# A change to a kernel

A Trainium2 kernel in raw Bass. Each change is traced through the code before it is run; then its result is given, and at the end why.

## The inputs

From the reference program:

~~~python
D_MODEL = 1024
BATCH = 1
SEQ = 256
DEPTH = 1
GRID_W = 64
CTX_LEN = 256
HG_HEADS = 4
HG_DK = 128
HG_DV = 128
GLA_HEADS = 4
GLA_DK = 64
GLA_DV = 128
GLA_GATE_RANK = 16
GLA_GATE_NORM = 16.0
HG_KW = HG_HEADS * HG_DK
HG_VW = HG_HEADS * HG_DV
GLA_KW = GLA_HEADS * GLA_DK
GLA_VW = GLA_HEADS * GLA_DV
D_MIX = HG_VW + GLA_VW
CHUNK = 64
PEER_HEADS = 8
PEER_NKEYS = 128
PEER_EXPERTS = PEER_NKEYS * PEER_NKEYS
PEER_DQ = 256
PEER_TOPK = 16
PEER_BLOCK = 128
ALPHA = (2.0 * DEPTH) ** 0.25
BETA = (8.0 * DEPTH) ** -0.25
EPS = 1e-6
LB_FLOOR = 1e-30
IN_SPLITS = (HG_KW, HG_KW, HG_KW, HG_VW, HG_VW, GLA_KW, GLA_KW, GLA_VW, GLA_VW, GLA_GATE_RANK, GLA_GATE_RANK)
D_IN = sum(IN_SPLITS)
IN_SPLIT_POINTS = [int(p) for p in np.cumsum(IN_SPLITS)[:-1]]
DEPTH_2 = 2
Q_BLOCK = 128
D_MIX_2 = D_MODEL
LRU_WIDTH = D_MIX_2 // 2
LRU_BLOCKS = 8
LRU_BLOCK_W = LRU_WIDTH // LRU_BLOCKS
CONV_W = 4
RG_C = 8.0
ATTN_WIDTH = D_MIX_2 - LRU_WIDTH
DIFF_HEADS = 4
DIFF_DH = DIFF_VDIM // 2
def setup_inputs(seed=0):
    out = dict(first_inputs(seed))
    for name, value in second_inputs(seed + 1).items():
        if name != "x":
            out[name + "_2"] = value
    return out
def setup_inputs(seed=0):
    import zlib
    import numpy as np
    out = dict(_drawn_inputs(seed))
    spreads = {}
    factors = {'ctx': 3.005,
     'c_ctx': 3.117,
     'b_ada': 3.127,
     'b_gk': 8.0,
     'hg_norm': 8.0,
     'gla_norm': 8.0,
     'ln1_g_2': 3.965,
     'ln2_g_2': 2.983,
     'gate_a_b_2': 8.0,
     'gate_x_b_2': 8.0,
     'lam_q1_2': 8.0,
     'lam_k1_2': 4.793,
     'lam_k2_2': 3.232,
     'subln_g_2': 8.0,
     'final_g_2': 2.889}
    for name, (base, spread) in spreads.items():
        noise = np.random.default_rng([zlib.crc32(name.encode()), seed]).standard_normal(out[name].shape)
        drawn = base * np.exp(spread * noise) if base else spread * noise
        out[name] = __import__('jax').numpy.asarray(drawn.astype(out[name].dtype))
    for name, factor in factors.items():
        out[name] = (out[name] * factor).astype(out[name].dtype)
    return out
~~~

## The kernel

This version passes the check below. Parts that the changes do not touch are left out, as marked.

~~~python
import math
from contextlib import ExitStack
import numpy as np
import concourse.bass as bass
from concourse import mybir
F32 = mybir.dt.float32
F32R = mybir.dt.float32r
I32 = mybir.dt.int32
U32 = mybir.dt.uint32
ALU = mybir.AluOpType
ACT = mybir.ActivationFunctionType
AX = mybir.AxisListType
P = 128
D = 1024
C = D // P
N = 256
NC = 256
L = N + NC
# ... lines 19 to 38 left out
FT = D_FF // P
# ... lines 40 to 44 left out
DH = 64
# ... lines 46 to 53 left out
    at, out = 0, {}
# ... lines 55 to 62 left out
        self.sem = sem
        self.base = 0
    def at(self, k):
        return self.base + k
# ... lines 67 to 75 left out
class Core:
    def __init__(self, nc, ctx):
# ... lines 78 to 81 left out
        self.bank = [ctx.enter_context(nc.psum_tensor(f"bank{i}", [P, 512], F32)) for i in range(8)]
        self.slot = [ctx.enter_context(nc.sbuf_tensor(f"slot{u}", [P, C, P], F32)) for u in range(U)]
        self.landed = [self.count(f"tile_landed_{u}") for u in range(U)]
# ... lines 85 to 87 left out
    def sb(self, ctx, name, shape, dt=F32):
        return ctx.enter_context(self.nc.sbuf_tensor(name, shape, dt))
# ... lines 90 to 108 left out
    used, free = core.tiles_used, core.bank_free
# ... lines 110 to 142 left out
        self.high, self.low = (core.sb(ctx, f"{name}_{part}", [P, C, n], F32R) for part in ("high", "low"))
        self.made = False
class Halver:
    def __init__(self, core, ctx, name):
        self.core = core
        self.tile_hi, self.tile_lo = (core.sb(ctx, f"{name}_tile_{part}", [P, 2, C, P], F32R) for part in ("high", "low"))
        self.hi_ready, self.lo_ready, self.hi_used, self.moving_split, self.low_split = (
            core.count(n) for n in ("tile_high_ready", "tile_low_ready", "tile_high_used", "moving_high", "moving_low"))
# ... lines 151 to 154 left out
        core, u = self.core, place % U
# ... lines 156 to 159 left out
    def lower(self, dve, place, i):
        core, slot = self.core, self.core.slot[place % U]
# ... lines 162 to 167 left out
        core, nc, skip = self.core, self.core.nc, not (opens and closes)
# ... lines 169 to 196 left out
    used, free = core.tiles_used, core.bank_free
# ... lines 198 to 257 left out
def norm_in(core, x, n, out, centre, groups, xc, sq, work):
    nc = core.nc
    mean_ready, centred, squared = core.count("mean_ready"), core.count("centred"), core.count("squared")
    var_ready, std_ready = core.count("var_ready"), core.count("std_ready")
# ... lines 262 to 315 left out
    shifted.passed(sum(C for g in groups if g[3] is not None))
def kernel_program(nc, a):
    with ExitStack() as ctx:
        core = Core(nc, ctx)
        vec = core.sb(ctx, "vec", [P, NVEC])
        const = core.sb(ctx, "const", [P, 4, P])
        core.avg = core.sb(ctx, "avg", [P, P])
        core.avg_head = core.sb(ctx, "avg_head", [P, P])
        core.zeros = core.sb(ctx, "zeros", [P, P])
        core.vcols = lambda name: vec[:, COLS[name][0]:COLS[name][0] + COLS[name][1]]
        core.col = lambda name, j: vec[:, COLS[name][0] + j:COLS[name][0] + j + 1]
        core.ident = const[:, 0, :]
        core.rot = const[:, 1, :]
        core.iota = const[:, 2, :]
        core.before = const[:, 3, :]
        core.x1 = core.sb(ctx, "x1", [P, C, N])
        core.mod = core.sb(ctx, "mod", [P, 48, 2])
        core.mod2 = core.sb(ctx, "mod2", [P, DEPTH_2 * 48, 1])
        core.c2s = core.sb(ctx, "c2s", [P, C, 1])
        core.gain = core.sb(ctx, "gain", [P, DEPTH_2, 2, C])
        core.rate = core.sb(ctx, "lru_rate", [P, DEPTH_2, 2, 4])
        first_mixer(core, a, vec, const)
        retrieval(core, a)
        core.h = core.sb(ctx, "h", [P, C, N])
# ... lines 340 to 348 left out
def front(core, ctx, a, vec, const):
# ... lines 350 to 353 left out
    high, low, tile_hi, tile_lo = 0, 16, 32, 40
    Z, LA, ZT, K, Q, H, LAT, MASK, ACC, SMALL = 48, 72, 96, 114, 138, 144, 160, 168, 172, 176
    V = tile_hi
    def at(name, kb, shape, dt=F32):
        return nc.alloc_sbuf_tensor_at(name, shape, dt, offset=arena + int(kb * KB))
    h_hi, h_lo = at("mixer_h_high", high, [P, C, L], F32R), at("mixer_h_low", low, [P, C, L], F32R)
    w_hi, w_lo = at("mixer_tile_high", tile_hi, [P, 2, C, P], F32R), at("mixer_tile_low", tile_lo, [P, 2, C, P], F32R)
# ... lines 361 to 366 left out
    mask = at("mask", MASK, [P, LEVELS + 1, P], I32)
    lb = at("lb_cols", SMALL, [P, 48])
    cs = at("cs", SMALL + 0.25, [P, C, 2])
    end = at("end", SMALL + 0.375, [P, 2, 3, 6])
    sums = at("head_sums", SMALL + 0.5625, [P, 4, 4])
    roots = at("head_roots", SMALL + 0.6875, [P, 4, 4])
    x = at("x", K, [P, C, L])
# ... lines 374 to 387 stand in the diff
    soft_t = [at("gate_soft_0", ZT, [P, 2, 4, N]), at("gate_soft_1", ZT + 8, [P, 2, 4, N]), at("gate_soft_2", LAT, [P, 2, 2, 2 * N])]
    keep_t = at("keep", ZT, [P, 6 * N])
    kd = at("decayed_keys", ZT, [P, 2, 3, 6, P])
    df, db, ql, kl = (at(name, LA + 6 * k, [P, 6, N]) for k, name in enumerate(("level_forward", "level_backward", "ql", "kl")))
# ... lines 392 to 402 left out
    HALVED = 12
# ... lines 404 to 410 left out
    S = core.count
    filled, vec_landed, const_landed, x_landed, parts_landed, gk2_zero = (S(n) for n in (
# ... lines 413 to 419 stand in the diff
        "vector_silu", "mean_ready", "centred", "squared", "var_ready", "std_ready", "opening_root", "normalised", "mod_columns_made", "mod_added"))
    turned = S("h_by_columns_made")
    h_made, h_high, h_low = S("h_made"), S("moving_high"), S("moving_low")
# ... lines 423 to 429 stand in the diff
        "gate_abs", "gate_exp", "softplus_ready", "log_sigmoid_ready", "key_log_ready", "gate_excess_abs", "keys_ready", "gate_clamped",
        "gate_excess_exp", "excess_ready", "la_made", "gla_scaled"))
    keep_made, summed = S("keep_filled"), S("sums_ready")
    kd_exp, kd_made, kd_turned, kt_made, ends = (S(n) for n in (
        "end_decays_ready", "decayed_keys", "keys_turned", "turned_keys_ready", "end_decays"))
    gaps, gaps_b, factors, sided, made, kept = (S(n) for n in (
        "level_gaps_forward", "level_gaps_backward", "level_factors", "level_sided", "level_products", "level_kept"))
    grown, stepped = S("growth_ready"), S("states_stepped")
# ... lines 438 to 457 left out
    with nc.Block() as block:
        @block.sync
        def _(sp):
            sp.dma_start(vec[:], a["vec"]).then_inc(vec_landed.sem, 16)
            sp.dma_start(x[:, 0:4, :], a["x"][:, 0:4, :]).then_inc(x_landed.sem, 16)
            sp.dma_start(x[:, 4:8, :], a["x"][:, 4:8, :]).then_inc(x_landed_2.sem, 16)
            for t in range(4):
                sp.dma_start(first_ada[t][:], a["w_ada"][t]).then_inc(ada_landed[0].sem, 16)
            sp.dma_start(const[:, 0:3, :], a["const"][0:3].rearrange("b p n -> p b n")).then_inc(const_landed.sem, 16)
            sp.dma_start(const[:, 3, :], a["const"][3 + EXPERTS]).then_inc(const_landed.sem, 16)
            for t in range(4, 16):
                sp.dma_start(first_ada[t][:], a["w_ada"][t]).then_inc(ada_landed[t // 4].sem, 16)
# ... lines 470 to 472 left out
            sp.wait_ge(gk2_zero.sem, 1)
# ... lines 474 to 483 stand in the diff
                if n < SLOTS + HALVED:
                    sp.wait_ge(lo_ready.sem, n - SLOTS + 1)
# ... lines 486 to 494 stand in the diff
                if n == 15:
                    for i in range(EARLY_LAST):
                        last_load(i)
                if n == 29:
                    sp.wait_ge(kept.sem, 4 * (LEVELS + 1))
                    for i in range(EARLY_LAST, C):
# ... lines 501 to 507 left out
        def _(act):
            def tile_high(n):
                u = n % SLOTS
                act.wait_ge(core.landed[u].sem, 16 * (n // SLOTS + 1))
                if n >= 2:
                    act.wait_ge(hi_used.sem, n - 1)
                    act.wait_ge(lo_ready.sem, n - 1)
                nc.scalar.activation(w_hi[:, n % 2], core.slot[u][:], ACT.Copy).then_inc(hi_ready.sem, 1)
            def absolute(g):
                if g < 2:
                    act.wait_ge(emptied.sem, 4 * g + 4)
                    nc.scalar.activation(soft_t[g][:], hg(z, g), ACT.Abs).then_inc(g_abs.sem, 1)
                else:
                    act.wait_ge(zg_made.sem, 4)
# ... lines 522 to 541 left out
            def empty(n):
# ... lines 543 to 561 left out
                ins.then_inc(emptied.sem, 1)
# ... lines 563 to 587 left out
            nc.scalar.activation(cs[:].rearrange("p c n -> p (c n)"), core.vcols("c"), ACT.Silu).then_inc(silued.sem, 1)
            nc.scalar.activation(core.c2s[:].rearrange("p c n -> p (c n)"), core.vcols("c_2"), ACT.Silu).then_inc(silued.sem, 1)
            act.wait_ge(bound.sem, 1)
            nc.scalar.activation(lbe, lbt, ACT.Exp).then_inc(lb_a.sem, 1)
            act.wait_ge(bound.sem, 2)
            nc.scalar.activation(log_lb, lbt, ACT.Ln, scale=2.0 ** 60).then_inc(lb_a.sem, 1)
            nc.scalar.activation(log_1mlb, lbv, ACT.Ln, scale=-1.0, bias=one).then_inc(lb_a.sem, 1)
# ... lines 595 to 609 stand in the diff
                for j, (lo, hi) in ((1, (0, NC)), (0, (NC, L))):
                    nc.scalar.activation(h_hi[:, c, lo:hi], x[:, c, lo:hi], ACT.Identity, bias=core.mod[:, c, j:j + 1],
                                         scale=core.mod[:, 8 + c, j:j + 1]).then_inc(h_high.sem, 1)
            for n in range(8):
                tile_high(n + 2)
# ... lines 615 to 618 left out
            exponent(0)
            exponent(1)
# ... lines 621 to 626 stand in the diff
            empty(9)
            excess_and_keys(1)
# ... lines 629 to 639 left out
            nc.scalar.activation(as_grid(h_cols[:]), swap_grid(h[:, :, NC:L]), ACT.Copy).then_inc(turned.sem, 1)
# ... lines 641 to 662 left out
            act.wait_ge(emptied.sem, T)
# ... lines 664 to 672 left out
        def _(dve):
            def tile_low(n):
                if n >= 2:
                    dve.wait_ge(used.sem, n - 1)
                dve.wait_ge(hi_ready.sem, n + 1)
                nc.vector.tensor_tensor(w_lo[:, n % 2], core.slot[n % SLOTS][:], w_hi[:, n % 2].bitcast(F32), ALU.subtract).then_inc(lo_ready.sem, 1)
# ... lines 679 to 686 stand in the diff
                    tile = last_ada[c]
                if c == 0:
                    if j >= 2:
                        dve.wait_ge(later_column.sem, j - 1 if j == 2 else j)
                    nc.vector.tensor_scalar(acc_d[j], tile[:], cs[:, c, 0:1], None, ALU.mult).then_inc(later_used.sem, 1)
                else:
                    dve.wait_ge(later_used.sem, t)
                    nc.vector.scalar_tensor_tensor(acc_d[j], tile[:], cs[:, c, 0:1], acc_d[j], ALU.mult, ALU.add).then_inc(later_used.sem, 1)
            def later_mod(j, k):
                dve.wait_ge(later_column.sem, j + k)
                nc.vector.tensor_tensor(core.mod[:, 16 + 8 * j:16 + 8 * (j + k), 0], core.bank[3 if j < 3 else 7][:, 8 * j:8 * (j + k)],
                                        core.vcols("b_ada")[:, 16 + 8 * j:16 + 8 * (j + k)], ALU.add).then_inc(later_added.sem, 1)
# ... lines 699 to 751 left out
            def step(i, d):
# ... lines 753 to 758 left out
                if i == 0:
                    nc.vector.tensor_copy(after[:, 0:4, :], core.bank[4 + 2 * d][:, :].rearrange("p (t n) -> p t n", n=P)).then_inc(stepped.sem, 1)
                    for r in range(2):
                        rows = slice(64 * r, 64 * r + 64)
                        nc.vector.tensor_copy(after[rows, 4:6, :], y[rows, :].rearrange("p (j n) -> p j n", j=2)[:, :, 128 * r:128 * r + 128])\
                            .then_inc(stepped.sem, 1)
                else:
# ... lines 766 to 770 left out
                    for rows, t, new in parts:
                        nc.vector.scalar_tensor_tensor(after[rows, t, :], before[rows, t, :], end[rows, d, i, t:t + 1], new, ALU.mult, ALU.add)\
                            .then_inc(stepped.sem, 1)
# ... lines 774 to 779 stand in the diff
            dve.wait_ge(vec_landed.sem, 16)
            bounds = Steps(dve, lb_v)
            bounds.then(nc.vector.tensor_tensor(lbv, core.vcols("lb"), core.vcols("lb"), ALU.subtract))
            nc.vector.tensor_copy(lbt, lbv).then_inc(bound.sem, 1)
            dve.wait_ge(lb_a.sem, 1)
# ... lines 785 to 787 left out
            bounds.then(nc.vector.tensor_scalar(lbv, lbv, 0.0, 1.0 - 1e-6, ALU.max, ALU.min))
            nc.vector.tensor_scalar(lbt, lbv, LB_FLOOR, None, ALU.max).then_inc(bound.sem, 1)
# ... lines 790 to 813 stand in the diff
                .then_inc(modded.sem, 1)
            dve.wait_ge(modded.sem, 1)
# ... lines 816 to 818 left out
            for c in range(C + 1):
                if c < C:
                    for j, (lo, hi) in ((1, (0, NC)), (0, (NC, L))):
                        nc.vector.tensor_scalar(h[:, c, lo:hi], x[:, c, lo:hi], core.mod[:, 8 + c, j:j + 1], core.mod[:, c, j:j + 1], ALU.mult, ALU.add)\
                            .then_inc(h_made.sem, 1)
                if c > 0:
                    dve.wait_ge(h_high.sem, 2 * c)
                    dve.wait_ge(h_made.sem, 2 * c)
                    nc.vector.tensor_tensor(h_lo[:, c - 1, :], h[:, c - 1, :], h_hi[:, c - 1, :].bitcast(F32), ALU.subtract).then_inc(h_low.sem, 1)
            tile_low(1)
            for n in range(8):
                tile_low(n + 2)
                for t in range(3 * n, 3 * n + 3):
                    later(t)
            later_mod(0, 2)
            dve.wait_ge(rank_ready.sem, 1)
            nc.vector.tensor_copy(rank[:, 0:NC], core.bank[2][0:32, 0:NC]).then_inc(rank_spread.sem, 1)
            nc.vector.tensor_copy(as_grid(rank[:, NC:L].rearrange("p (o n) -> p o n", o=1)),
                                  swap_grid(core.bank[2][0:32, NC:L].rearrange("p (o n) -> p o n", o=1))).then_inc(rank_spread.sem, 1)
            tile_low(10)
            dve.wait_ge(later_used.sem, 24)
            log_sigmoid(0)
            log_sigmoid(1)
            tile_low(11)
            for d in range(2):
                for j in range(2):
                    dve.wait_ge(gated.sem, 2 * d + j + 1)
                    nc.vector.tensor_scalar(z[:, :, 6 * d + 4 + j, :], core.bank[4 + 2 * d + j][:, :].rearrange("p (s n) -> p s n", s=2),
                                            core.col("b_gk", 2 * d + j), None, ALU.add).then_inc(zg_made.sem, 1)
            clamp(0)
            clamp(1)
            later_mod(2, 1)
            dve.wait_ge(later_added.sem, 2)
            nc.vector.tensor_scalar(core.mod[:, 32:40, 0], core.mod[:, 32:40, 0], 1.0, None, ALU.add).then_inc(later_added.sem, 1)
            log_gate(0)
# ... lines 854 to 866 left out
            dve.wait_ge(emptied.sem, 10)
# ... lines 868 to 893 left out
            dve.wait_ge(later_used.sem, 32)
# ... lines 895 to 900 left out
            for g in range(4):
# ... lines 902 to 906 left out
                else:
                    for r in range(2):
                        head = 2 * g + r
                        nc.vector.scalar_tensor_tensor(swap_grid(mix[:, head:head + 1, :]), as_grid(src[:, r:r + 1, :]), core.col("gla_norm", 0),
# ... lines 911 to 928 stand in the diff
                if j == 2:
                    pe.wait_ge(later_added.sem, 1)
                for m in range(C):
                    k = 8 * j + m
                    last = nc.tensor.matmul(core.bank[3 if j < 3 else 7][:, k:k + 1], acc_d[j][:, m * P:m * P + P], one, start=True, stop=True)
                last.then_inc(later_column.sem, 1)
# ... lines 935 to 951 stand in the diff
                pe.wait_ge(core.landed[u].sem, 16 * (n // SLOTS + 1))
                pe.wait_ge(emptied.sem, n - 2 if n < 24 else n - 1)
                if w < 24:
                    for c in range(C):
                        last = nc.tensor.matmul(bank[:, 0:N], core.slot[u][:, c, :], h[:, c, NC:L], start=(c == 0), stop=(c == C - 1))
# ... lines 957 to 964 left out
            def turn_keys(k):
# ... lines 966 to 971 left out
                else:
                    pe.wait_ge(emptied.sem, 22)
# ... lines 974 to 976 left out
            def level(k):
# ... lines 978 to 980 left out
                else:
                    pe.wait_ge(zg_made.sem, 4)
# ... lines 983 to 991 left out
            def grow(i, d):
                s, c = met[d][i]
                tt = 2 * s + c
                if i == 0 and d == 0:
                    pe.wait_ge(kt_made.sem, 12)
                    pe.wait_ge(emptied.sem, 24)
# ... lines 998 to 1002 left out
                for j in range(2):
                    last = nc.tensor.matmul(core.bank[5 + 2 * d][:, 256 * j:256 * j + 256], kd[:, d, i, 4 + j, :], v_b[:, tt, 256 * j:256 * j + 256],
# ... lines 1005 to 1040 stand in the diff
            last.then_inc(rank_ready.sem, 1)
            tile(8)
            pe.wait_ge(rank_spread.sem, 2)
# ... lines 1044 to 1052 stand in the diff
                level(l)
                whole_tile(19 + l)
            for k in range(6):
                turn_keys(k)
# ... lines 1057 to 1072 left out
            for g in OUTPUTS:
                if g == 0:
                    pe.wait_ge(emptied.sem, T)
# ... lines 1076 to 1087 left out
            for k in range(4):
# ... lines 1089 to 1091 left out
                for r in range(2):
                    for c in range(2):
                        head = 2 * k + r
                        g, j = (c, head) if head < 4 else (2 + head % 2, 2 * c + (head - 4) // 2)
                        last = nc.tensor.transpose(core.bank[4 + k][:, r * N + c * P:r * N + c * P + P], normed[:, g, j, :], core.ident)
                last.then_inc(o_turned.sem, 1)
    for u in range(SLOTS):
        core.landed[u].passed(16 * len(range(u, T, SLOTS)))
# ... lines 1100 to 1109 stand in the diff
                 (grown, 6), (stepped, 38), (q_decay, 2), (q_ready, 2), (o_made, 4), (o_squared, 4), (o_rooted, 1), (o_recip, 1),
                 (o_normed, 4), (o_turned, 4), (mixed, 6), (sg_made, 1)))
class CentredParts:
    def __init__(self, core, ctx_sb, name, x, out, gain, shift, banks):
        self.core, self.x, self.out, self.gain, self.shift = core, x, out, gain, shift
# ... lines 1115 to 1117 left out
        self.mean_ready, self.centred, self.squared, self.var_ready, self.std_ready, self.inverted, self.scaled, self.shifted = (
            core.count(f"{name}_{part}") for part in ("mean_ready", "centre_done", "square_done", "var_done", "std_done", "inverse_done", "scale_done", "shift_done"))
    def tensor_mean(self, pe, c):
        ins = self.core.nc.tensor.matmul(self.mean, self.core.avg[:], self.x[:, c, :], start=(c == 0), stop=(c == C - 1))
        if c == C - 1:
            ins.then_inc(self.mean_ready.sem, 1)
    def tensor_var(self, pe):
        for c in range(C):
            pe.wait_ge(self.squared.sem, self.squared.at(c + 1))
            last = self.core.nc.tensor.matmul(self.var, self.core.avg[:], self.sq[:, c, :], start=(c == 0), stop=(c == C - 1))
        last.then_inc(self.var_ready.sem, 1)
    def vector(self, dve):
        nc = self.core.nc
        dve.wait_ge(self.mean_ready.sem, self.mean_ready.at(1))
# ... lines 1132 to 1140 left out
    def scalar(self, act):
        nc = self.core.nc
        for c in range(C):
            act.wait_ge(self.centred.sem, self.centred.at(c + 1))
            nc.scalar.activation(self.sq[:, c, :], self.xc[:, c, :], ACT.Square).then_inc(self.squared.sem, 1)
        act.wait_ge(self.var_ready.sem, self.var_ready.at(1))
# ... lines 1147 to 1154 left out
def mixer_to_query(core, a, mix, h, within, halver, split, qt):
# ... lines 1156 to 1166 left out
    loaded, late_loaded, doubled, used, added = core.count("residual_loaded"), core.count("late_out_loaded"), core.count("residual_scaled"), core.tiles_used, core.count("residual_gated")
# ... lines 1168 to 1175 left out
    with nc.Block() as block:
# ... lines 1177 to 1190 left out
        def _(pe):
# ... lines 1192 to 1194 left out
            def project_two():
# ... lines 1196 to 1199 left out
                for c in range(C):
                    pe.wait_ge(halver.low_split.sem, halver.low_split.at(c + 1))
                    for u in range(2):
# ... lines 1203 to 1205 left out
                        low = nc.tensor.matmul(out, halver.tile_lo[:, u, c, :], split.high[:, c, :], start=False, stop=(c == C - 1))
# ... lines 1207 to 1262 left out
        def _(dve):
# ... lines 1264 to 1266 left out
            def low(c):
# ... lines 1268 to 1352 left out
    at, names = 0, {}
    sets = []
    for tt in range(2):
        at = next(places)
# ... lines 1357 to 1366 left out
        core.count(x) for x in ("keys_loaded", "keys_scored", "choose_vector_steps", "choice_exp", "choice_ready",
                                "choice_turned", "choice_kept", "scores_kept"))
    used, geled = core.tiles_used, core.count("early_gelu")
# ... lines 1370 to 1518 left out
    used, geled = core.tiles_used, core.count("early_gelu")
# ... lines 1520 to 1621 left out
def experts(core, ctx, a, weights, split, side, early):
# ... lines 1623 to 1629 left out
    used = core.tiles_used
# ... lines 1631 to 1635 left out
    S = DEPTH_2 * 6
# ... lines 1637 to 1646 left out
    with nc.Block() as block:
# ... lines 1648 to 1691 left out
        def _(pe):
# ... lines 1693 to 1724 left out
            def rows_in(j):
                full = {t // C: (t // 3, t % 3) for t in range(C - 1, 3 * THREES, C)}
                rows = [None, None]
# ... lines 1728 to 1932 left out
        self.core, self.x, self.out, self.gain, self.shift, self.var = core, x, out, gain, shift, bank[:, 0:N]
        self.sq = core.sb(ctx, f"{name}_squares", [P, C, N])
        self.std, self.rstd = (core.sb(ctx, f"{name}_{part}", [P, N]) for part in ("std", "rstd"))
        self.squared, self.var_ready, self.std_ready, self.inverted, self.scaled, self.shifted = (core.count(f"{kind}_{part}") for kind in (name.rsplit("_", 1)[0],) for part in (
            "squared", "var_ready", "std_ready", "inverted", "scaled", "shifted"))
# ... lines 1938 to 1967 left out
        self.core, self.x, self.first, self.gate, self.products = core, x, first, gate, products
# ... lines 1969 to 1982 left out
        self.core, self.x, self.first = core, x, first
        self.by_token = room[:, 0:2 * D // N, :].rearrange("p (t k) n -> p t (k n)", t=2)
        self.kept_0, self.kept_1, self.turned, self.joined, self.mean_ready, self.centred, self.squared, self.var_ready = (core.count(n) for n in (
            "retrieved_kept_0", "retrieved_kept_1", "retrieved_turned", "retrieved_joined", "retrieved_mean", "retrieved_centred",
            "retrieved_squared", "retrieved_variance"))
# ... lines 1988 to 1993 left out
        core, nc = self.core, self.core.nc
# ... lines 1995 to 2013 left out
        core, nc, x = self.core, self.core.nc, self.x
# ... lines 2015 to 2041 left out
        core, nc = self.core, self.core.nc
# ... lines 2043 to 2050 left out
        core, nc, x = self.core, self.core.nc, self.x
# ... lines 2052 to 2075 left out
        self.core, self.a, self.cos, self.sin, self.hide, self.lam = core, a, cos, sin, hide, lam
# ... lines 2077 to 2083 left out
        a, sem = self.a, self.loaded.sem
# ... lines 2085 to 2131 left out
def mix_layer(core, ctx, a, l, x, mods, cos, sin, hide, lam, next_tiles, router):
# ... lines 2133 to 2165 left out
    used = core.tiles_used
# ... lines 2167 to 2170 left out
    with nc.Block() as block:
# ... lines 2172 to 2188 left out
        def _(pe):
            def tile(n):
                w, u, bank = ORDER[n], n % U, core.bank[n % 2]
                pe.wait_ge(core.landed[u].sem, core.landed[u].at(16 * (n // U + 1)))
                if n >= 2:
                    pe.wait_ge(emptied.sem, emptied.at(n - 1))
                if w < 16:
                    for c in range(C):
                        if n == 0:
                            pe.wait_ge(first.shifted.sem, first.shifted.at(c + 1))
                        last = nc.tensor.matmul(bank[:, 0:N], core.slot[u][:, c, :], h[:, c, :], start=(c == 0), stop=(c == C - 1))
                else:
                    for tt in range(2):
                        for c in range(C):
                            last = nc.tensor.matmul(bank[:, tt * P:tt * P + P], h[:, c, tt * P:tt * P + P], core.slot[u][:, c, :],
                                                    start=(c == 0), stop=(c == C - 1))
                last.then_inc(used.sem, 1)
# ... lines 2206 to 2219 left out
            def scores(g):
# ... lines 2221 to 2225 left out
                for c in range(2):
                    rows = slice(DH * c, DH * c + DH)
# ... lines 2228 to 2494 left out
def feed_forward(core, ctx, gu, down, next_tiles):
# ... lines 2496 to 2502 left out
    used, free = core.tiles_used, core.pair_free
    silued, ready, own = core.count("ffn_silu"), core.count("ffn_hidden"), core.count("ffn_vector_steps")
# ... lines 2505 to 2586 left out
def routed_feed_forward(core, ctx, a, x, gate):
# ... lines 2588 to 2604 left out
    M = P
# ... lines 2606 to 2615 left out
    NB = 3
    w_hi = [sb(f"wide_high{i}", [P, 4, 512], F32R) for i in range(NB)]
    w_lo = [sb(f"wide_low{i}", [P, 4, 512], F32R) for i in range(NB)]
# ... lines 2619 to 2621 left out
    h_hi, h_lo = sb("moe_hid_high", [P, FT, M], F32R), sb("moe_hid_low", [P, FT, M], F32R)
# ... lines 2623 to 2627 left out
    hi_ready, lo_ready, used = core.count("wide_high_ready"), core.count("wide_low_ready"), core.count("wide_used")
    silued, hid_made, turned, hid_high, hid_ready = (core.count(n) for n in (
        "moe_silu", "moe_hidden", "moe_hidden_turned", "moe_hidden_high", "moe_hidden_low"))
    picks, gathered, x_high, x_ready, backs, y_made, y_kept, y_split, scattered, added, columns, pick_turned = (core.count(n) for n in (
# ... lines 2632 to 3008 left out
        at, n = COLS[name]
# ... lines 3010 to 3037 left out
    at = np.cumsum([0, 512, 512, 512, 512, 512, 256, 256, 512, 512, 16, 16])
# ... lines 3039 to 3078 left out
~~~

## The check

Each version is built for the chip and then run in the instruction-level simulator with its race detector on. The run must end, and the outputs must be finite and agree with the reference within bounds. A version can fail by a data race, a semaphore race, a deadlock, NaN or inf, wrong values, a read of memory that it has not written, or a refusal by the build. The simulator fills memory that was never written with NaN and refuses most reads of bytes that still belong to an earlier tile. The race detector takes semaphore waits and drains, with what follows from them, as order. Queue order serves between TensorE's matmuls and transposes, except in the row-tile case below; on another engine it does not order a compute instruction's write after an earlier compute instruction's read, whatever the distance. It also counts as data races, when nothing orders them, two engines on one PSUM bank and 32-partition quadrant, reads included; two matmuls from different row tiles of one tiling mode into one bank and quadrant; and two Pool instructions in which different Q7 cores both read or both write the same 16 partitions, the cores being counted from each operand's start partition. A wait on an engine's compute instruction covers its earlier compute instructions. Most reads of SBUF or PSUM bytes last written under another tensor's name are refused, padding included.

## Change 1, to the kernel above

~~~diff
--- before.py
+++ after.py
@@ -374,14 +374,15 @@
     h = at("h_mixer", H, [P, C, L])
     dev = at("deviation", Q, [P, 2, L])
     first_ada = [at(f"ada_first_{t}", Z + 4 * t, [P, D]) for t in range(16)]
-    later_ada = [at(f"ada_later_{t}", LA + 4 * t, [P, D]) for t in range(6)]
+    RING = 12
+    later_ada = [at(f"ada_later_{t}", (LA if t < 6 else K - 24) + 4 * t, [P, D]) for t in range(RING)]
     last_ada = [at(f"ada_last_{t}", kb, [P, D]) for t, kb in enumerate((low + 2, low + 6, low + 10, K + 8, K + 12, K + 16, K + 20, MASK))]
     EARLY_LAST = 3
     acc_even, acc_odd = at("mod_rows_0", ACC, [P, D])[:], core.slot[3][:].rearrange("p c m -> p (c m)")
     acc_d = [acc_even, acc_odd, acc_even, acc_even]
-    x_sums = at("x_sums", ACC, [P, 2, L])
-    sq_sums = core.slot[3][:].rearrange("p c m -> p (c m)").rearrange("p (k n) -> p k n", k=2)
-    mod_rows = at("mod_first_rows", low, [2, 2, D])
+    cs_wide = at("cs_wide", MASK, [P, C, 32])
+    strip_sum = at("strip_sum", SMALL + 0.875, [P, 2])
+    mod_rows = at("mod_first_rows", low, [P, 2, D])
     rank_w = at("rank_w", LAT, [P, C, 32])
     gk2 = at("gk2", LAT + 1, [32, 2, 256])
     rank = at("rank", LAT + 3, [32, L])
@@ -413,7 +414,7 @@
         "front_filled", "vec_landed", "const_landed", "x_landed", "mixer_parts_landed", "rank_weights_cleared"))
     x_landed_2 = S("x_landed_2")
     ada_landed = [S(f"ada_first_landed_{g}") for g in range(4)]
-    later_landed = [S(f"ada_later_landed_{g}") for g in range(6)]
+    later_landed = [S(f"ada_later_landed_{g}") for g in range(RING)]
     last_landed = [S("ada_last_landed_early"), S("ada_last_landed_late")]
     mask_landed = S("mask_landed")
     silued, mean_ready, centred, squared, var_ready, std_ready, rooted, normal, column, modded = (S(n) for n in (
@@ -423,7 +424,7 @@
     hi_ready, lo_ready, hi_used, used, emptied = (S(n) for n in (
         "front_tile_high", "front_tile_low", "front_high_used", "front_tiles_used", "front_tiles_emptied"))
     later_used, later_column, later_added = (S(n) for n in ("ada_later_used", "mod_later_columns", "mod_later_added"))
-    x_summed, sq_summed, ada_used, rows_kept = S("x_summed"), S("squares_summed"), S("ada_first_used"), S("mod_rows_kept")
+    cs_cleared, cs_widened, strips, ada_used, rows_kept = S("cs_wide_cleared"), S("cs_widened"), S("strip_sum_made"), S("ada_first_used"), S("mod_rows_kept")
     rank_ready, rank_spread, gated, zg_made = (S(n) for n in ("rank_ready", "rank_spread", "gate_inputs", "gate_inputs_kept"))
     bound, lb_a, lb_v = S("bounds_ready"), S("bounds_scalar_steps"), S("bounds_vector_steps")
     g_abs, g_exp, g_soft, g_ls, g_diff, g_gap, keyed, g_low, e_exp, e_log, la_made, landed_g = (S(n) for n in (
@@ -474,10 +475,10 @@
             for d in range(2):
                 sp.dma_start(gk2[16 * d:16 * d + 16, d, :], a["w_gk2"][:, d, :]).then_inc(parts_landed.sem, 16)
             def later_load(t):
-                sp.dma_start(later_ada[t % 6][:], a["w_ada"][16 + t]).then_inc(later_landed[t % 6].sem, 16)
+                sp.dma_start(later_ada[t % RING][:], a["w_ada"][16 + t]).then_inc(later_landed[t % RING].sem, 16)
             def last_load(i):
                 sp.dma_start(last_ada[i][:], a["w_ada"][40 + i]).then_inc(last_landed[i >= EARLY_LAST].sem, 16)
-            sp.wait_ge(ada_used.sem, 12)
+            sp.wait_ge(ada_used.sem, 3)
             for t in range(6):
                 later_load(t)
             for n in range(SLOTS, T):
@@ -486,9 +487,13 @@
                 else:
                     sp.wait_ge(used.sem, n - SLOTS + 1)
                 core.load_tile(sp, n % SLOTS, a["w_in"][TILES[n]])
-                if n < 9:
+                if n == 4:
+                    sp.wait_ge(h_low.sem, C)
+                    for t in range(6, RING):
+                        later_load(t)
+                if 5 <= n < 9:
                     for t in range(3 * n - 3, 3 * n):
-                        sp.wait_ge(later_used.sem, t - 5)
+                        sp.wait_ge(later_used.sem, t - RING + 1)
                         later_load(t)
                 if n == 12:
                     sp.dma_start(mask[:], a["mask"].rearrange("l p n -> p l n")).then_inc(mask_landed.sem, 16)
@@ -595,15 +600,15 @@
             for c in range(C):
                 act.wait_ge(centred.sem, c + 1)
                 nc.scalar.activation(h[:, c, :], x[:, c, :], ACT.Square).then_inc(squared.sem, 1)
-            tile_high(0)
-            act.wait_ge(ada_used.sem, C)
-            for k in range(2):
-                nc.scalar.activation(mod_rows[:, 0, 512 * k:512 * k + 512], core.bank[k][0:2, :], ACT.Copy).then_inc(rows_kept.sem, 1)
             act.wait_ge(var_ready.sem, 1)
             nc.scalar.activation(dev[:, 0, :], core.bank[5][:, :], ACT.Sqrt, bias=core.col("eps", 0)).then_inc(std_ready.sem, 1)
+            act.wait_ge(ada_used.sem, 2)
+            for k in range(2):
+                nc.scalar.activation(mod_rows[:, 0, 512 * k:512 * k + 512], core.bank[k][:, :], ACT.Copy).then_inc(rows_kept.sem, 1)
+            act.wait_ge(ada_used.sem, 4)
+            nc.scalar.activation(mod_rows[:, 1, 0:512], core.bank[2][:, :], ACT.Copy).then_inc(rows_kept.sem, 1)
+            tile_high(0)
             tile_high(1)
-            act.wait_ge(ada_used.sem, 2 * C)
-            nc.scalar.activation(mod_rows[:, 1, 0:512], core.bank[2][0:2, :], ACT.Copy).then_inc(rows_kept.sem, 1)
             act.wait_ge(modded.sem, 2)
             for c in range(C):
                 act.wait_ge(normal.sem, c + 1)
@@ -621,6 +626,7 @@
             tile_high(10)
             softplus(0)
             softplus(1)
+            act.wait_ge(later_used.sem, 24)
             empty(8)
             tile_high(11)
             excess_and_keys(0)
@@ -679,8 +685,8 @@
             def later(t):
                 j, c = t // C, t % C
                 if j < 3:
-                    dve.wait_ge(later_landed[t % 6].sem, 16 * (t // 6 + 1))
-                    tile = later_ada[t % 6]
+                    dve.wait_ge(later_landed[t % RING].sem, 16 * (t // RING + 1))
+                    tile = later_ada[t % RING]
                 else:
                     late = c >= EARLY_LAST
                     dve.wait_ge(last_landed[late].sem, 16 * (C - EARLY_LAST if late else EARLY_LAST))
@@ -774,6 +780,7 @@
             nc.vector.memset(core.avg[:], 1.0 / D).then_inc(filled.sem, 1)
             nc.vector.memset(core.zeros[:], 0.0).then_inc(filled.sem, 1)
             nc.vector.memset(core.avg_head[:], 1.0 / P).then_inc(filled.sem, 1)
+            nc.vector.memset(cs_wide[:], 0.0).then_inc(cs_cleared.sem, 1)
             nc.vector.memset(gk2[:], 0.0).then_inc(gk2_zero.sem, 1)
             dve.sem_inc(core.bank_free.sem, U)
             dve.sem_inc(core.pair_free.sem, 2)
@@ -790,24 +797,23 @@
             dve.wait_ge(lb_a.sem, 3)
             bounds.then(nc.vector.tensor_scalar(log_lb, log_lb, 60.0 * LN2, None, ALU.subtract))
             nc.vector.tensor_tensor(lb_gap, log_1mlb, log_lb, ALU.subtract).then_inc(bound.sem, 1)
-            for k, landed in enumerate((x_landed, x_landed_2)):
-                dve.wait_ge(landed.sem, 16)
-                nc.vector.tensor_reduce(x_sums[:, k, :], x[:, 4 * k:4 * k + 4, :].rearrange("p c n -> p n c"), AX.X, ALU.add).then_inc(x_summed.sem, 1)
+            dve.wait_ge(silued.sem, 1)
+            dve.wait_ge(cs_cleared.sem, 1)
+            nc.vector.tensor_copy(cs_wide[:, :, 0:2], cs[:]).then_inc(cs_widened.sem, 1)
             dve.wait_ge(mean_ready.sem, 1)
             for c in range(C):
                 nc.vector.tensor_tensor(x[:, c, :], x[:, c, :], core.bank[4][:, :], ALU.subtract).then_inc(centred.sem, 1)
-            for k in range(2):
-                dve.wait_ge(squared.sem, 4 * k + 4)
-                nc.vector.tensor_reduce(sq_sums[:, k, :], h[:, 4 * k:4 * k + 4, :].rearrange("p c n -> p n c"), AX.X, ALU.add).then_inc(sq_summed.sem, 1)
+            dve.wait_ge(const_landed.sem, 32)
+            nc.vector.tensor_reduce(strip_sum[:], core.ident.rearrange("p (j m) -> p m j", j=4)[:, 0:2, :], AX.X, ALU.add).then_inc(strips.sem, 1)
             dve.wait_ge(std_ready.sem, 1)
             nc.vector.reciprocal(dev[:, 1, :], dev[:, 0, :]).then_inc(rooted.sem, 1)
             dve.wait_ge(rooted.sem, 1)
             dve.wait_ge(squared.sem, C)
             for c in range(C):
                 nc.vector.tensor_tensor(x[:, c, :], x[:, c, :], dev[:, 1, :], ALU.mult).then_inc(normal.sem, 1)
+            dve.wait_ge(ada_used.sem, 4)
+            nc.vector.tensor_copy(mod_rows[:, 1, 512:1024], core.bank[3][:, :]).then_inc(rows_kept.sem, 1)
             tile_low(0)
-            dve.wait_ge(ada_used.sem, 2 * C)
-            nc.vector.tensor_copy(mod_rows[:, 1, 512:1024], core.bank[3][0:2, :]).then_inc(rows_kept.sem, 1)
             dve.wait_ge(column.sem, 2)
             nc.vector.tensor_tensor(core.mod[:, 0:16, :], core.bank[6][:, 0:32].rearrange("p (t n) -> p t n", n=2),
                                     core.vcols("b_ada")[:, 0:16].rearrange("p (t n) -> p t n", n=1).broadcast_to([P, 16, 2]), ALU.add)\
@@ -911,18 +917,20 @@
                                                        swap_grid(lat[:, head:head + 1, :]), ALU.mult, ALU.mult).then_inc(mixed.sem, 1)
         @block.tensor
         def _(pe):
-            def rows(t):
-                w, c = t // C, t % C
-                if t % 4 == 0:
-                    pe.wait_ge(ada_landed[t // 4].sem, 64)
+            def rows(g):
+                w = g // 2
+                pe.wait_ge(ada_landed[g].sem, 64)
                 for k in range(2):
-                    last = nc.tensor.matmul(core.bank[2 * w + k][0:2, :], cs[:, c, :], first_ada[t][:, 512 * k:512 * k + 512], start=(c == 0), stop=(c == C - 1))
+                    for j in range(4):
+                        t = 4 * g + j
+                        last = nc.tensor.matmul(core.bank[2 * w + k][32 * j:32 * j + 32, :], cs_wide[:, t % C, :], first_ada[t][:, 512 * k:512 * k + 512],
+                                                start=(g % 2 == 0), stop=(g % 2 == 1))
                 last.then_inc(ada_used.sem, 1)
             def first_columns(w):
                 pe.wait_ge(rows_kept.sem, 2 * w + 2)
                 for m in range(C):
                     k = 2 * (w * C + m)
-                    last = nc.tensor.matmul(core.bank[6][:, k:k + 2], mod_rows[:, w, m * P:m * P + P], core.ident[0:2, 0:2], start=True, stop=True)
+                    last = nc.tensor.matmul(core.bank[6][:, k:k + 2], mod_rows[:, w, m * P:m * P + P], strip_sum[:], start=True, stop=True)
                 last.then_inc(column.sem, 1)
             def columns(j):
                 pe.wait_ge(later_used.sem, 8 * j + 8)
@@ -935,17 +943,32 @@
             def tile(n):
                 out = tile_bank(n)[:, :]
                 pe.wait_ge(hi_ready.sem, n + 1)
-                if n >= 2:
-                    pe.wait_ge(emptied.sem, n - 1 if n < 9 or n == 10 else n - 3)
+                pe.wait_ge(emptied.sem, n - 1 if n < 9 or n == 10 else n - 3)
                 for c in range(C):
-                    if n == 0:
-                        pe.wait_ge(h_low.sem, c + 1)
                     nc.tensor.matmul(out, w_hi[:, n % 2, c, :], h_hi[:, c, :], start=(c == 0), stop=False)
                     last = nc.tensor.matmul(out, w_hi[:, n % 2, c, :], h_lo[:, c, :], start=False, stop=False)
                 last.then_inc(hi_used.sem, 1)
                 pe.wait_ge(lo_ready.sem, n + 1)
                 for c in range(C):
                     last = nc.tensor.matmul(out, w_lo[:, n % 2, c, :], h_hi[:, c, :], start=False, stop=(c == C - 1))
+                last.then_inc(used.sem, 1)
+            def first_pair():
+                pe.wait_ge(hi_ready.sem, 2)
+                pe.wait_ge(lo_ready.sem, 1)
+                for c in range(C):
+                    pe.wait_ge(h_low.sem, c + 1)
+                    for n in range(2):
+                        nc.tensor.matmul(core.bank[n][:, :], w_hi[:, n, c, :], h_hi[:, c, :], start=(c == 0), stop=False)
+                        last = nc.tensor.matmul(core.bank[n][:, :], w_hi[:, n, c, :], h_lo[:, c, :], start=False, stop=False)
+                        if c == C - 1:
+                            last.then_inc(hi_used.sem, 1)
+                        if n == 0:
+                            last = nc.tensor.matmul(core.bank[0][:, :], w_lo[:, 0, c, :], h_hi[:, c, :], start=False, stop=(c == C - 1))
+                            if c == C - 1:
+                                last.then_inc(used.sem, 1)
+                pe.wait_ge(lo_ready.sem, 2)
+                for c in range(C):
+                    last = nc.tensor.matmul(core.bank[1][:, :], w_lo[:, 1, c, :], h_hi[:, c, :], start=False, stop=(c == C - 1))
                 last.then_inc(used.sem, 1)
             def whole_tile(n):
                 u, w, bank = n % SLOTS, TILES[n], tile_bank(n)
@@ -1005,36 +1028,33 @@
                                             start=True, stop=True)
                 last.then_inc(grown.sem, 1)
             pe.wait_ge(filled.sem, 2)
-            for i in range(8):
+            for i in range(5):
                 nc.tensor.matmul(core.bank[7][:, :].rearrange("p (o n) -> p o n", o=4), core.zeros[:],
                                  core.zeros[:].rearrange("p (o n) -> p o n", o=1).broadcast_to([P, 4, P]), start=True, stop=True)
-            pe.wait_ge(silued.sem, 1)
+            for c in range(C):
+                if c % 4 == 0:
+                    pe.wait_ge((x_landed_2 if c else x_landed).sem, 16)
+                last = nc.tensor.matmul(core.bank[4][:, :], core.avg[:], x[:, c, :], start=(c == 0), stop=(c == C - 1))
+            last.then_inc(mean_ready.sem, 1)
+            pe.wait_ge(cs_widened.sem, 1)
             rows(0)
+            for c in range(C):
+                pe.wait_ge(squared.sem, c + 1)
+                last = nc.tensor.matmul(core.bank[5][:, :], core.avg[:], h[:, c, :], start=(c == 0), stop=(c == C - 1))
+            last.then_inc(var_ready.sem, 1)
             rows(1)
-            for k in range(2):
-                pe.wait_ge(x_summed.sem, k + 1)
-                last = nc.tensor.matmul(core.bank[4][:, :], core.avg[:], x_sums[:, k, :], start=(k == 0), stop=(k == 1))
-            last.then_inc(mean_ready.sem, 1)
-            for t in range(2, 10):
-                rows(t)
-            for k in range(2):
-                pe.wait_ge(sq_summed.sem, k + 1)
-                last = nc.tensor.matmul(core.bank[5][:, :], core.avg[:], sq_sums[:, k, :], start=(k == 0), stop=(k == 1))
-            last.then_inc(var_ready.sem, 1)
-            for t in range(10, 14):
-                rows(t)
-            pe.wait_ge(const_landed.sem, 32)
+            rows(2)
+            pe.wait_ge(strips.sem, 1)
             first_columns(0)
-            for t in range(14, 16):
-                rows(t)
+            rows(3)
             first_columns(1)
-            for n in range(5):
+            first_pair()
+            for n in range(2, 6):
                 tile(n)
             columns(0)
-            tile(5)
             tile(6)
+            tile(7)
             columns(1)
-            tile(7)
             pe.wait_ge(parts_landed.sem, 48)
             for c in range(C):
                 last = nc.tensor.matmul(core.bank[2][0:32, :], rank_w[:, c, :], h[:, c, :], start=(c == 0), stop=(c == C - 1))
@@ -1044,9 +1064,10 @@
             for d in range(2):
                 for j in range(2):
                     nc.tensor.matmul(core.bank[4 + 2 * d + j][:, :], gk2[:, d, j * P:j * P + P], rank[:], start=True, stop=True).then_inc(gated.sem, 1)
+            tile(9)
             columns(2)
-            for n in range(9, HALVED):
-                tile(n)
+            tile(10)
+            tile(11)
             for n in range(HALVED, 19):
                 whole_tile(n)
             for l in range(6):
@@ -1100,10 +1121,10 @@
     for c, k in ((silued, 2), (mean_ready, 1), (centred, C), (squared, C), (var_ready, 1), (std_ready, 1), (h_high, 2 * C), (h_low, C)):
         c.passed(k)
     core.retire(((filled, 3), (vec_landed, 16), (const_landed, 32), (x_landed, 16), (x_landed_2, 16), (parts_landed, 48), (gk2_zero, 1), (mask_landed, 16),
-                 *((c, 64) for c in ada_landed), *((c, 64) for c in later_landed), (last_landed[0], 16 * EARLY_LAST), (last_landed[1], 16 * (C - EARLY_LAST)),
+                 *((c, 64) for c in ada_landed), *((c, 32) for c in later_landed), (last_landed[0], 16 * EARLY_LAST), (last_landed[1], 16 * (C - EARLY_LAST)),
                  (rooted, 1), (normal, C), (turned, 1), (column, 2), (modded, 2), (h_made, 2 * C),
                  (hi_ready, HALVED), (lo_ready, HALVED), (hi_used, HALVED), (used, T), (emptied, T), (later_used, 32), (later_column, 4), (later_added, 4),
-                 (x_summed, 2), (sq_summed, 2), (ada_used, 16), (rows_kept, 4), (rank_ready, 1), (rank_spread, 2), (gated, 4), (zg_made, 4), (bound, 3), (lb_a, 3), (lb_v, 6),
+                 (cs_cleared, 1), (cs_widened, 1), (strips, 1), (ada_used, 4), (rows_kept, 4), (rank_ready, 1), (rank_spread, 2), (gated, 4), (zg_made, 4), (bound, 3), (lb_a, 3), (lb_v, 6),
                  (g_abs, 3), (g_exp, 3), (g_soft, 3), (g_ls, 3), (g_diff, 2), (g_gap, 8), (keyed, 8), (g_low, 8), (e_exp, 2), (e_log, 2),
                  (la_made, 2), (landed_g, 1), (keep_made, 2), (summed, 4), (kd_exp, 6), (kd_made, 6), (kd_turned, 12), (kt_made, 12), (ends, 4),
                  (gaps, LEVELS), (gaps_b, LEVELS), (factors, 4 * LEVELS), (sided, 4 * LEVELS + 1), (made, LEVELS + 1), (kept, 4 * (LEVELS + 1)),
~~~

### Trace

1. Hunks in order.
 - Buffers: `RING = 12`; `later_ada` 6..11 move to `K - 24 + 4t`. `x_sums` and `sq_sums` go. `cs_wide` comes at `MASK`, `strip_sum` at `SMALL + 0.875`, and `mod_rows` grows to 128 partitions.
 - Semaphores: twelve `later_landed`; new `cs_cleared`, `cs_widened`, `strips`; `x_summed` and `sq_summed` go.
 - SP: waits `ada_used` 3; later loads 6..11 at n == 4, the rest at n = 5..8.
 - ACT: mod-row copies are full-height and reordered; a wait `later_used` 24 precedes `empty(8)`.
 - DVE: ring indices, the memset and widening copy, the strip reduction, the bank 3 copy before `tile_low(0)`.
 - PE: `rows(g)` in four column strips, `first_columns` with `strip_sum`, `first_pair`, mean and variance straight from x and h, tile and column order.
 - Retire counts.

2. Arena bytes. `first_ada` covers 48..112 KiB. `later_ada` 0..5 cover 72..96, and 6..11 start at 114-24+24 = 114 and end at 138. x is 8·512·4 = 16 KiB at 114..130; `dev` starts at 138, h at 144. `cs_wide` is 1 KiB at 168, below ACC at 172. `strip_sum` is 8 bytes at 176.875; `roots` ends at 176.75. What else lies there, and the arena's end, are in left-out lines. `mod_rows` keeps 8 KiB per partition, at 16..24, under `h_lo`.

3. Do the first later loads overwrite live weights? They land on `first_ada` 6..11. `rows(1)` reads t = 4..7 and `rows(2)` reads 8..11; `ada_used` 3 follows `rows(2)`. That wait covers the earlier matmuls too.

4. Can the loads at n == 4 hit x while it is read? Readers of x are the PE mean, the ACT squares, the DVE h and the ACT `h_hi`. The DVE waits `h_high` 2c and `h_made` 2c before each `h_low`, so `h_low` = 8 means both last readers finished. The mean and the squares lie behind `mean_ready` and `squared` 8. `sp.wait_ge(h_low.sem, C)` closes it.

5. Ring counts. n = 5 loads 12..14, n = 6 15..17, n = 7 18..20, n = 8 21..23: twenty-four in all, two per slot, so 32 each. Load 12 waits `later_used` 1, the read of slot 0; load 23 waits 12, the read of slot 11. The reader waits `16 * (t // RING + 1)`: 16 for t = 6, 32 for t = 12. A second load starts only after the first was consumed, so no increments mix.

6. Does the SP order close a cycle? n = 4 needs `lo_ready` 2, which is `tile_low(1)`, already after every `h_low`. later(6) runs in DVE trip n = 2, after `tile_low(4)`, whose tile loads before the wait. n = 8 waits `lo_ready` 6 (`tile_low(5)`, trip 3) and `later_used` up to 12, trip 3's end; trip 3 needs loads 9..11, issued at n = 4. later(12) in trip 4 needs `tile_low(6)` and the load at n = 5. later(21) in trip 7 follows tile 9, loaded at n = 9 after `lo_ready` 7. No cycle.

7. The K region afterwards: can a key be written over `later_ada` 6..11 still being read? The DVE waits `later_used` 24 before `log_sigmoid`; ACT now waits 24 before `empty(8)`. ACT's earlier work writes z (48..72) for eight tiles and `soft_t` at 96..112, as far as printed. later(23) needs `tile_high(9)`, `tile_low(9)`, tile 7 and its own load at n = 8, none of which waits for anything behind the ACT wait, so it cannot stall. The bodies of `empty` and of the key helpers are left out.

8. `cs_wide`: the memset raises `cs_cleared`; the DVE waits for it and `silued` 1, then copies columns 0..1. PE waits `cs_widened`. The mask DMA at n == 12 waits `lo_ready` 10; `tile_low(9)` waited `used` 8, a PE tile after all `rows`. Closed.

9. `rows(g)` by hand. g = 0: w = 0, t = 0..3, strip j takes chunk j with start. g = 1: t = 4..7, chunks 4..7 accumulate, stop. g = 2, 3 do likewise in banks 2 and 3. Output is [32, 512] at partitions 0, 32, 64, 96; stationary is [128, 32], moving [128, 512]. Does a start on one strip wipe another? The Trainium skill's PSUM page gives the zero region as bank × quadrants written, so strips are independent, and the row tile is the whole array, so there is no row-tile collision. Its TensorE page puts column tiles at these four starts. All 128 partitions get written, rows 2..31 of each strip with zero.

10. `strip_sum`: ident split as (j m), j = 4, m = 32, taken 0:2 and summed over j: one at p = 32j + m for m = 0, 1. Then `mod_rows.T @ strip_sum` gives [128, 2], adding the four strips per column. `const_landed` 32 precedes the reduction and `strips` precedes the use. Values equal the old sum up to rounding.

11. `rows_kept`: could the DVE increment meet the wait for 2? The DVE needs `ada_used` 4, and `rows(3)` is queued after `first_columns(0)`. So 2 is ACT's alone, and 4 needs all. ACT reads banks 0 and 1 while PE writes 2 and 3; then ACT has bank 2 and the DVE bank 3. `h_lo` overwrites `mod_rows` only after `column` 2.

12. Removed waits on x by the DVE: PE waits both x semaphores before `mean_ready`, so centring in place is ordered behind the DMA. Normalising waits `squared` 8, which also implies centring completed. h is rewritten after `std_ready`, hence after the variance reads of the squares.

13. `first_pair`: for n = 0 at c = 7, `hi_used` 1 fires on the last `w_hi[0]` use, then `used` 1 on the last `w_lo[0]` use; n = 1 gives `hi_used` 2; the tail gives `used` 2. `tile_high(2)` needs `hi_used` 1, `tile_low(2)` needs `used` 1: safe. `hi_ready` 2 comes before the `modded` wait on ACT; on the DVE `tile_low(0)`, which raises `lo_ready` 1, precedes the `column` wait. `tile_low(1)` follows h and needs no PE tile. Banks 0 and 1 were emptied through `rows_kept`. `tile_bank` is left out; the two-apart `emptied` counts fit n % 2.

14. Later PE order. `columns(0)` after tile 5 needs `later_used` 8, trip 2, which wants `used` 3. `columns(1)` needs 16, trip 5, which wants `used` 6. later(16) wants `later_column` 1, given. later(23) wants `used` 8, tile 7, before `columns(1)`. Tile 9 before `columns(2)`: its bank is not printed. Before the change nothing made tile 9 wait for `later_mod(2, 1)` to read bank 3, so its bank could not be 3; bank 2 fits, and `rank_spread` 2 was awaited. `tile_low(11)` needs `used` 10, tile 9, now earlier. Tile 10 needs `emptied` 9, reached after `later_used` 24.

15. Retire: `ada_used` 4, `rows_kept` 4, the three new ones 1 each. All match the increments. Net semaphore growth is seven; the total is not printed.

16. Forecast: no fault was found. The riskiest access is the DMA over x and K at n == 4, closed by the `h_low` wait on one side and the ACT wait for `later_used` 24 on the other. What remains is in left-out lines (`empty`, `tile_bank`, other users of 130..138 and 176.875). A pass is expected; a data race is the likeliest miss.

Verdict before the run: it passes the check (chance of passing: 82 in 100).

### Result

The version passed the check. It also gave the right result on a Trainium2 chip.

## Why change 1 passed

A near version failed with a data race:

~~~text
RaceCondition: Single-core race (core 0)
WRITE(la_54) without proper synchronization with prior op WRITE(ada_later_3_89) that updates ada_later_landed_3 to 64, but this WRITE only waited on ada_later_landed_3 >= 48. The prior op is SDMA packets on HWDGE queue of SP (qSPDynamicHW) engines 0,1,2,3,4,5,6,7,8,9,10,11,12,13,14,15 (#56 on engine 0).
Prior Instruction I-207 :  SP DMACopy wait:S[ada_later_used]>=16 out=[dt.float32@ada_later_3_89_set:[[1024, 128], [1, 1024]]] in=[dt.float32@in_w_ada_set+4849664:[[1024, 128], [1, 1024]]] queue=qSPDynamicHW mode=Copy oob_is_err=True cce_op=AluOpType.bypass single_packet=False ant_dge_precooked=True  update:S[ada_later_landed_3]+=16
[cut]
~~~

From that version to this one (the hunks that bear on the fault; 6 others are left out):

~~~diff
--- before.py
+++ after.py
@@ -375,5 +375,6 @@
     dev = at("deviation", Q, [P, 2, L])
     first_ada = [at(f"ada_first_{t}", Z + 4 * t, [P, D]) for t in range(16)]
-    later_ada = [at(f"ada_later_{t}", LA + 4 * t, [P, D]) for t in range(6)]
+    RING = 12
+    later_ada = [at(f"ada_later_{t}", (LA if t < 6 else K - 24) + 4 * t, [P, D]) for t in range(RING)]
     last_ada = [at(f"ada_last_{t}", kb, [P, D]) for t, kb in enumerate((low + 2, low + 6, low + 10, K + 8, K + 12, K + 16, K + 20, MASK))]
     EARLY_LAST = 3
@@ -487,7 +488,11 @@
                     sp.wait_ge(used.sem, n - SLOTS + 1)
                 core.load_tile(sp, n % SLOTS, a["w_in"][TILES[n]])
-                if n < 12:
-                    for t in range(2 * n, 2 * n + 2):
-                        sp.wait_ge(later_used.sem, t - 5)
+                if n == 4:
+                    sp.wait_ge(h_low.sem, C)
+                    for t in range(6, RING):
+                        later_load(t)
+                if 5 <= n < 9:
+                    for t in range(3 * n - 3, 3 * n):
+                        sp.wait_ge(later_used.sem, t - RING + 1)
                         later_load(t)
                 if n == 12:
@@ -622,4 +627,5 @@
             softplus(0)
             softplus(1)
+            act.wait_ge(later_used.sem, 24)
             empty(8)
             tile_high(11)
@@ -829,6 +835,7 @@
             for n in range(8):
                 tile_low(n + 2)
-                for t in range(2 * n, 2 * n + 2):
+                for t in range(3 * n, 3 * n + 3):
                     later(t)
+            later_mod(0, 2)
             dve.wait_ge(rank_ready.sem, 1)
             nc.vector.tensor_copy(rank[:, 0:NC], core.bank[2][0:32, 0:NC]).then_inc(rank_spread.sem, 1)
@@ -836,7 +843,5 @@
                                   swap_grid(core.bank[2][0:32, NC:L].rearrange("p (o n) -> p o n", o=1))).then_inc(rank_spread.sem, 1)
             tile_low(10)
-            for t in range(16, 20):
-                later(t)
-            later_mod(0, 2)
+            dve.wait_ge(later_used.sem, 24)
             log_sigmoid(0)
             log_sigmoid(1)
@@ -848,6 +853,4 @@
                                             core.col("b_gk", 2 * d + j), None, ALU.add).then_inc(zg_made.sem, 1)
             clamp(0)
-            for t in range(20, 24):
-                later(t)
             clamp(1)
             later_mod(2, 1)
~~~

The easiest place to break is the reuse of the staging ring: the `later_ada` tiles lie in bytes that the gate stage writes next. The near version shows it. Its slot 3 had four loads; I-207, reading `in_w_ada_set+4849664` (37 × 131072, so t = 21), brings `ada_later_landed_3` to 64. There `later(20)` to `later(23)` stood after `log_sigmoid` and `clamp(0)`, so the deepest wait on that slot before them was 48, for `later(15)`. The write of `la_54` was ordered only behind 48. Its instruction is cut; a DVE or ACT gate write between `later(15)` and `later(21)` is likely.

The passing version consumes all 24 tiles in `range(3 * n, 3 * n + 3)` and puts `dve.wait_ge(later_used.sem, 24)` before `log_sigmoid(0)`. Those lines already stood in the kernel before change 1. Change 1 adds slots 6 to 11 over the K region, and for ACT `act.wait_ge(later_used.sem, 24)` before `empty(8)`; at the other end `sp.wait_ge(h_low.sem, C)` keeps loads 6 to 11 off x until its readers end. The rule is the message's: a compute write over bytes that an earlier DMA of SP's queue wrote needs a wait that implies that DMA's full count. The skill's DMA page agrees that only the full increment means the data landed.

The trace in hindsight. Step 7 decided it, with steps 4 and 5: `later_used` 24 stands before `log_sigmoid(0)` on the DVE and before `empty(8)` on ACT, and the recounted ring gives 32 per slot. Step 4's list of the readers of x leaves out the DVE's in-place centring and normalising, which come earlier in the DVE's queue than `h_low` and so are covered by the same wait. Steps 6 and 8 used three slots for SLOTS, which is not printed; the bodies of `empty` and the key helpers (step 7) and `tile_bank` (steps 13 and 14, where tile 9 in bank 2 was inferred) were left out. The pass settles, for the check, the doubts over bank choice, the bytes at 130..138 and 176.875, and space. The correct chip run shows the right result there. Removing either wait for 24 alone was not run.

To carry over. When a DMA staging ring is laid over a later stage's buffers, find for each slot the last load's semaphore count and check that every engine's first write to those bytes follows a wait that implies it, not the count of the load before.
